# A change to a kernel

A Trainium2 kernel in raw Bass for eight cores. Each change is traced through the code before it is run; then its result is given, and at the end why.

## The inputs

From the reference program:

~~~python
D_MODEL = 1024
BATCH = 1
SEQ = 16384
DEPTH = 1
DEC_BATCH = 128
DEC_SEQ = 8
PAST_LEN = 16384
N_HEADS = 16
N_KV_HEADS = 4
HEAD_DIM = D_MODEL // N_HEADS
GROUP = N_HEADS // N_KV_HEADS
ATTN_WIDTH = N_HEADS * HEAD_DIM
KV_WIDTH = N_KV_HEADS * HEAD_DIM
WINDOW = 128
BLOCK = 128
ROPE_THETA = 10000.0
CONV_WIDTH = D_MODEL
CONV_K = 3
N_META = 16
EPS = 1e-6
NEG_INF = -1e30
IN_SIZES = (ATTN_WIDTH, KV_WIDTH, KV_WIDTH, ATTN_WIDTH,
            CONV_WIDTH, CONV_WIDTH, CONV_WIDTH, CONV_WIDTH, D_MODEL, D_MODEL)
IN_WIDTH = sum(IN_SIZES)
def setup_inputs(seed: int = 0) -> dict:
    key = jax.random.key(seed)
    ks = jax.random.split(key, 16)
    f32 = jnp.float32
    nrm = lambda k, shape, scale=1.0: jax.random.normal(k, shape, f32) * scale
    return {
        'x_prompt': nrm(ks[0], (BATCH, SEQ, D_MODEL)),
        'x_sample': nrm(ks[1], (DEC_BATCH, DEC_SEQ, D_MODEL)),
        'cache_k': nrm(ks[2], (DEPTH, DEC_BATCH, WINDOW, N_KV_HEADS, HEAD_DIM)),
        'cache_v': nrm(ks[3], (DEPTH, DEC_BATCH, WINDOW, N_KV_HEADS, HEAD_DIM)),
        'state_conv': nrm(ks[4], (DEPTH, DEC_BATCH, CONV_K - 1, CONV_WIDTH)),
        'meta_tokens': nrm(ks[5], (N_META, D_MODEL)),
        'norm_w': 1.0 + nrm(ks[6], (DEPTH, D_MODEL), 0.02),
        'w_in': nrm(ks[7], (DEPTH, D_MODEL, IN_WIDTH), D_MODEL ** -0.5),
        'q_norm_w': 1.0 + nrm(ks[8], (DEPTH, HEAD_DIM), 0.02),
        'k_norm_w': 1.0 + nrm(ks[9], (DEPTH, HEAD_DIM), 0.02),
        'sinks': nrm(ks[10], (DEPTH, N_HEADS)),
        'conv_w': nrm(ks[11], (DEPTH, CONV_K, CONV_WIDTH), CONV_K ** -0.5),
        'w_proj_a': nrm(ks[12], (DEPTH, ATTN_WIDTH, D_MODEL), ATTN_WIDTH ** -0.5),
        'w_proj_b': nrm(ks[13], (DEPTH, CONV_WIDTH, D_MODEL), CONV_WIDTH ** -0.5),
        'w_out': nrm(ks[14], (DEPTH, D_MODEL, D_MODEL), D_MODEL ** -0.5),
    }
~~~

## The kernel

This version passes the check below. Parts that the changes do not touch are left out, as marked.

~~~python
import contextlib
import itertools
import numpy as np
import concourse.bass as bass
import concourse.mybir as mybir
from concourse.bass_utils import run_bass_kernel_spmd
F32 = mybir.dt.float32
BF16 = mybir.dt.bfloat16
AF = mybir.ActivationFunctionType
ALU = mybir.AluOpType
AX = mybir.AxisListType
D = 1024
NCORES = 8
NSEQ = 16
EPS = 1e-6
PAST_LEN = 16384
N_META = 16
IN_W = 8704
OFF = {"q": 0, "k": 1024, "v": 1280, "za": 1536, "b": 2560, "c": 3584, "h": 4608,
       "zb": 5632, "ga": 6656, "gb": 7680}
SAMPLE, HALO, NU = 16, 17, 18
TOK = NU * 128
XU = [SAMPLE, HALO] + list(range(16))
NX = len(XU)
QU = [SAMPLE] + list(range(16))
QITEMS = [("kv", u) for u in XU] + [("q0", u) for u in QU] + [("q1", u) for u in QU]
NQ = len(QITEMS)
QLAG = 3
NQB = 4
Q_WEIGHT = {"kv": 1.0, "q0": 2.0, "q1": 2.0}
TILES = [(2048, 128, 130)] + [(t * 512, 512, 512) for t in range(4)]
NB = 8 * len(TILES)
MITEMS = [(j, 1) for j in range(8)] + [(j, t) for j in range(8) for t in range(2, 5)]
NM = len(MITEMS)
CONV_END, M_RATE = 11, 1.6
PRE_J, Q_J = 2, 7
ITEMS = [(0, 0), (0, 1), (1, 0), (1, 1)] + [(j, t) for t in range(2, 5) for j in range(PRE_J)]
ITEMS += [(j, t) for j in range(PRE_J, 8) for t in range(5)]
ITEM = {jt: k for k, jt in enumerate(ITEMS)}
K_PRE, K_Q = PRE_J * 5, Q_J * 5
KINDS = ("c", "h", "zb", "b")
STEPS = [(u, gp) for u in [SAMPLE] + list(range(16)) for gp in range(2)]
NS = len(STEPS)
NF = 2 + 32
LEAD = 3
RING = 8
FA_SHARE = 11
Q_SMALL = 0.6
Q_FULL_TILES = (4 + Q_SMALL) * (Q_J - PRE_J) - 2.2
def fill_of(i):
    f = i + LEAD
    return f if 0 <= f < NF else None
def make_plan():
    plan = []
    due = []
    def add(*ev):
        plan.append(ev)
        for d in list(due):
            d[0] -= 1
            if d[0] <= 0:
                due.remove(d)
                plan.append(d[1])
    def conv(k, e):
        add("B", k, e)
        if k < NB and ITEMS[k][1] == 4 and 4 * ITEMS[k][0] + e not in (26, 27):
            due.append([2, ("W", 4 * ITEMS[k][0] + e + RING)])
    def steps():
        for k in range(NB + (K_Q == NB)):
            for e in range(4 if k < NB else 3):
                yield k, e
    todo = steps()
    plan += [("W", 0), ("W", 1)]
    after = {(0, e): 2 + e for e in range(4)}
    for t in range(2, 5):
        k = ITEM[1, t - 1]
        for n, ke in enumerate(((k - 1, 2), (k - 1, 3), (k, 0), (k, 1))):
            after[ke] = 2 + 4 * (t - 1) + n
    add("X", 0)
    plan += [("W", 2), ("W", 3)]
    add("X", 1)
    for k, e in itertools.islice(todo, 4 * K_PRE):
        conv(k, e)
        if (k, e) in after:
            x = after[k, e]
            add("X", x)
            if x == 3:
                plan += [("W", ch) for ch in range(4, RING)]
            if x in (10, 14):
                add("L", "wq%d" % (x // 4 - 2))
    add("L", "masks")
    t, load, full = 0, 0.0, 0
    weight = [Q_WEIGHT[q[0]] for q in QITEMS] + [1.0] * QLAG
    total = sum(weight)
# ... lines 94 to 108 left out
    def merge():
        for m, (j, t) in enumerate(MITEMS):
            for e in range(4):
                yield "M", m, e
            if m < 8:
                yield "M4", j
    def merged(ev):
        add(*ev)
        if ev[0] == "M4":
            for e in range(4):
                due.append([1 + e, ("W", 32 + 4 * ev[1] + e + RING)])
        elif ev[1] >= 8 and MITEMS[ev[1]][1] == 4 and MITEMS[ev[1]][0] < 6:
            due.append([2, ("W", 64 + 4 * MITEMS[ev[1]][0] + ev[2] + RING)])
    todo_m = merge()
    conv_w = sum(1.0 if ITEMS[k][1] else 0.25 for k in range(K_Q, NB) for _ in range(4))
    conv_rate = conv_w / (CONV_END + LEAD + 1)
    room = 0.0
    for i in range(-LEAD, NS + 3):
        room += conv_rate if i <= CONV_END else M_RATE
        slot = []
# ... lines 129 to 142 left out
        for n, ev in enumerate(slot):
# ... lines 144 to 146 left out
                conv(*ev[1:])
            else:
                merged(ev)
        if len(slot) < 2:
            add("PV", i - 1)
        if i == 5:
            plan.extend([("W", 34), ("W", 35)])
        if i == CONV_END:
            for ke in todo:
                conv(*ke)
    for ev in todo_m:
        if ev[0] == "M" and ev[2] == 0 and ("ALONE",) not in plan:
            plan.append(("ALONE",))
# ... lines 160 to 166 left out
def build_program():
    nc = bass.Bass("TRN2", target_bir_lowering=False)
    def din(name, shape):
        return nc.dram_tensor(name, shape, F32, kind="ExternalInput").ap()
    def dout(name, shape):
        return nc.dram_tensor(name, shape, F32, kind="ExternalOutput").ap()
# ... lines 173 to 200 left out
    BASE = 16512
    R1 = 145600
    R2 = R1 + 13696
    def sb(name, off, shape, dt=F32):
        return nc.alloc_sbuf_tensor_at("s_" + name, shape, dt, offset=BASE + off)
    plan = make_plan()
    M_ALONE = next(ev[1] for ev in plan[plan.index(("ALONE",)):] if ev[0] == "M")
    shared = [ev for ev in plan[:plan.index(("ALONE",))] if ev[0] in ("M", "M4")]
    with contextlib.ExitStack() as st:
        def sem(name):
            return st.enter_context(nc.semaphore("s_" + name))
        pair = [st.enter_context(nc.psum_tensor("p_pair%d" % i, [128, 2, 512], F32)) for i in range(4)]
        def bank(i):
            return pair[i // 2][:, i % 2, :]
        def bank_bf(i, n):
            return bank(i).bitcast(BF16)[:, 0:n * 128].rearrange("p (a b) -> p a b", b=128)
        def conv_bank(k, e):
            return (6, 7, 0, 1)[e] if k < K_Q else (6, 5, 6, 5)[e]
        def merge_bank(*ev):
            if ev in shared:
                return bank((6, 5)[shared.index(ev) % 2])
            return bank(2 * ev[2] + ev[1] % 2)
        XT_BANK, Q_BANK = (4, 5), (2, 3, 4, 5)
        SC, PVO, ZA_BANK = pair[0], pair[1], (4, 7)
        xnT = sb("xnT", 0, [128, 8, TOK], BF16)
# ... lines 226 to 240 left out
        mhalf = sb("mhalf", 110016, [128, 1])
        cpo = sb("cpo", 109856, [128, 8, 2])
        convh = sb("convh", 109920, [128, 8, 3])
        KT = sb("KT", 110592, [128, NU, 2, 128], BF16)
        V65 = sb("V65", 119808, [128, NU, 4, 65], BF16)
        ring = [sb("ring%d" % i, 129216 + 2048 * i, [128, 8, 128], BF16) for i in range(RING)]
        xbuf = [sb("xbuf%d" % i, 80384 + 4096 * i, [128, D]) for i in range(4)]
        xnb = [sb("xnb%d" % i, 96768 + 2048 * i, [128, D], BF16) for i in range(2)]
        nwb = sb("nwb", 100864, [128, D])
        cbuf = sb("cbuf", R1, [128, 520])
        ybuf = sb("ybuf", R1 + 2080, [128, 512])
        gbuf = sb("gbuf", R1 + 4128, [128, 512])
        ubuf = [sb("ubuf%d" % i, R1 + 6176 + 2080 * i, [128, 514]) for i in range(3)]
        us = [sb("us%d" % i, R1 + 12416 + 640 * i, [128, 16, 10]) for i in range(2)]
        cso = stT
        wqkv = [sb("wqkv%d" % i, R2 + 8192 * i, [128, 8, 512], BF16) for i in range(2)]
        rot = sb("rot", R2 + 16384, [128, NU, 2, 64])
        QO = R2 + 25600
# ... lines 259 to 263 left out
        vf = sb("vf", QO + 23552, [128, 256])
        tabk = sb("tabk", 96768, [128, NU, 2, 64])
        wza = [sb("wza%d" % i, R2 + 2048 * i, [128, 8, 128], BF16) for i in range(8)]
        ckT = sb("ckT", R2 + 16384, [128, 2, NSEQ, 128], BF16)
        V65c = sb("V65c", R2 + 24576, [128, NSEQ, 4, 65], BF16)
        za = [sb("za%d" % i, R2 + (32896, 16384)[i], [128, 8, 256]) for i in range(2)]
        za_s = sb("za_s", 129216 + 2 * 2048, [128, 8, 128])
        PT = [sb("PT%d" % i, R2 + 41088 + 4096 * i, [128, 2, 2, 512], BF16) for i in range(2)]
        th = sb("th", R2 + 49280, [128, 512])
        oT = [sb("oT%d" % i, R2 + (16384, 24576)[i // 2] + 1024 * (i % 2), [128, 4, 128], BF16) for i in range(4)]
        onb = [sb("onb%d" % i, R2 + 51328 + 1024 * i, [128, 4, 128], BF16) for i in range(2)]
        mix_s = sb("mix_s", R1 + 8192, [128, 8, 128], BF16)
        mix_0 = sb("mix_0", R1, [128, 8, 512], BF16)
# ... lines 277 to 281 left out
        xo = [sb("xo%d" % i, 110592 + 4096 * i, [128, D]) for i in range(4)]
        xo += [sb("xo%d" % (i + 4), 4096 * i, [128, D]) for i in range(9)]
        NXO = len(xo)
        d_nw, d_cw, d_const, d_rot, d_id, d_copy = sem("nw_full"), sem("convw_full"), sem("const_full"), sem("rot_full"), sem("id_full"), sem("copied")
        d_x = [sem("x%d_full" % i) for i in range(4)]
        d_wq = [sem("wqkv%d_full" % i) for i in range(3)]
        d_ring = [sem("ring%d_full" % i) for i in range(RING)]
        d_ck, d_mask, d_wza, d_wo = sem("cache_full"), sem("masks_full"), sem("wza_full"), sem("wo_full")
        d_kv = {15: sem("kv15_stored"), SAMPLE: sem("kv16_stored")}
        d_conv = sem("conv_stored")
        d_xo = [sem("xo%d_full" % i) for i in range(NXO)]
        d_y = [sem("y%d_stored" % i) for i in range(NXO)]
        s_xsq, s_xln, s_xrt, s_xn, s_xtr, s_xev = (sem("x_squared"), sem("x_mean"), sem("x_rinv"), sem("x_normed"),
# ... lines 295 to 301 left out
        s_cev, s_u, s_y0, s_y1, s_y2, s_y3 = (sem("c_evicted"), sem("u_done"), sem("tap2"), sem("tap1"), sem("tap0"),
                                              sem("conv_b"))
        s_usin, s_car, s_e1, s_e2, s_sz, s_g, s_ob = (sem("state_in"), sem("carried"), sem("zb_exp"), sem("zb_log"),
                                                      sem("zb_sig"), sem("zb_gate"), sem("ob_done"))
        s_cpo, s_cso, s_half = sem("conv_p_out"), sem("conv_s_out"), sem("half_taps")
# ... lines 307 to 314 left out
        def ucol(u):
            return slice(u * 128, (u + 1) * 128)
        def heads(ap, n):
            return ap[:, 0:n * 64].rearrange("p (h d) -> p h d", d=64)
        def halves(ap):
            return ap.rearrange("p (h t d) -> p h t d", t=2, d=32)
        def products(n):
            return tCS[n % 2][:, :, 0:n_heads(n) * 64]
        def n_heads(n):
            return 4 if QITEMS[n][0] == "kv" else 8
        def next_u(k):
            j, t = ITEMS[k]
            return ubuf[ITEM[j, t + 1] % 3]
        def n_carry(k):
            j, t = ITEMS[k]
            return len([i for i in range(ITEM[j, t - 1] + 1) if ITEMS[i][1] in (1, 2, 3)])
        def wait_turned(e, n):
            for i in range(n, max(n - NQB, -1), -1):
                e.wait_ge(d_qT[i % NQB], 16 * (i // NQB + 1))
        def consumed(*ev):
            if ev[0] == "M4":
                return s_ps, ev[1] + 1
            return (s_sa, s_m1, s_sb, s_m2)[ev[2]], ev[1] + 1
        def mix_of(u):
            if u == SAMPLE:
                return mix_s[:]
            return mix_0[:, :, ucol(u)] if u < 4 else mix_1[:, :, ucol(u - 4)]
        def turned(n):
            return oT[n if n < 2 else 2 + n % 2]
        def sync_program(e):
            def load_x(i):
                if i >= 4:
                    e.wait_ge(s_xn, i - 3)
                e.dma_start(out=xbuf[i % 4][:], in_=xin[XU[i] * 128:(XU[i] + 1) * 128, :]).then_inc(d_x[i % 4], 16)
            load_x(0)
            e.dma_start(out=nwb[:], in_=norm_w.unsqueeze(0).broadcast_to([128, D])).then_inc(d_nw, 16)
            load_x(1)
            e.dma_start(out=convw[:], in_=conv_w).then_inc(d_cw, 16)
# ... lines 353 to 356 left out
            for dst, src in ((wqk[:, 0, :], qnw.unsqueeze(0).broadcast_to([128, 64])),
                             (wqk[:, 1, :], knw.unsqueeze(0).broadcast_to([128, 64])),
                             (esink[:], sinks.unsqueeze(0).broadcast_to([128, 16])),
                             (esink_s[:], sinks_s)):
                e.dma_start(out=dst, in_=src).then_inc(d_const, 16)
            for ev in plan:
                if ev[0] == "Q" and NX <= ev[1] < NX + 2 * NSEQ:
# ... lines 364 to 384 left out
            def load_xo(i):
                e.dma_start(out=xo[i % NXO][:], in_=xin[QU[i] * 128:(QU[i] + 1) * 128, :]).then_inc(d_xo[i % NXO], 16)
# ... lines 387 to 406 left out
        def tensor_program(e):
            e.wait_ge(d_id, 16)
            for ev in plan:
                if ev[0] == "X":
                    i = ev[1]
                    e.wait_ge(s_xn, i + 1)
                    if i >= 2:
                        e.wait_ge(s_xev, i - 1)
                    tp = bank_bf(XT_BANK[i % 2], 8)
                    for k in range(8):
                        ins = e.transpose(out=tp[:, k, :], in_=xnb[i % 2][:, k * 128:(k + 1) * 128], identity=ident[:])
                    ins.then_inc(s_xtr, 1)
                elif ev[0] == "B" and ev[1] < NB:
                    _, k, ty = ev
                    j, t = ITEMS[k]
                    c0, w, wh = TILES[t]
                    ch = 4 * j + ty
                    if t == 0:
                        e.wait_ge(d_ring[ch % RING], 16 * (ch // RING + 1))
                    if ty == 0 and k < K_PRE:
                        e.wait_ge(s_xev, 2 + 4 * t)
                    if k == K_Q and ty == 1:
                        e.wait_ge(s_rp, NQ)
                        e.wait_ge(s_ssum, NQ)
                    elif k > K_Q and ty < 2:
                        e.wait_ge((s_g, s_y3)[ty], k)
                    elif k >= K_Q and ty >= 2:
                        e.wait_ge((s_cev, s_u)[ty - 2], k + 1)
                    elif k > 0:
                        e.wait_ge((s_cev, s_u, s_g, s_y3)[ty], k)
                    width = wh if ty < 2 else w
                    o = bank(conv_bank(k, ty))[:, 0:width]
                    for kk in range(8):
                        ins = e.matmul(o, lhsT=ring[ch % RING][:, kk, :], rhs=xnT[:, kk, c0:c0 + width],
                                       start=(kk == 0), stop=(kk == 7))
                    ins.then_inc(s_b[ty], 1)
                elif ev[0] == "Q":
                    t = ev[1]
                    if t < NQ:
                        kind, u = QITEMS[t]
# ... lines 447 to 455 left out
                        for k in range(8):
                            ins = e.matmul(bank(Q_BANK[t % 4]), lhsT=xnT[:, k, ucol(u)], rhs=wqkv[w % 2][:, k, :],
                                           start=(k == 0), stop=(k == 7))
                        ins.then_inc(s_qmm, 1)
                elif ev[0] in ("S0", "S1") and 0 <= ev[1] < NS:
                    i, kb = ev[1], int(ev[0][1])
# ... lines 462 to 503 left out
                elif ev[0] == "PV" and 0 <= ev[1] < NS:
# ... lines 505 to 524 left out
                    else:
                        for g2 in range(2):
                            for c in range(4):
                                for kb in range(2):
                                    ku = u if kb == 1 else (HALO if u == 0 else u - 1)
                                    ins = e.matmul(PVO[:, g2, c * 65:(c + 1) * 65],
                                                   lhsT=pk[kb][:, g2, c * 128:(c + 1) * 128],
                                                   rhs=V65[:, ku, 2 * gp + g2, :], start=(kb == 0), stop=(kb == 1))
                    ins.then_inc(s_pv, 1)
                elif ev[0] == "M4":
                    j = ev[1]
                    g = shared.index(ev)
                    e.wait_ge(*consumed(*shared[g - 2]))
                    for n, src in enumerate((xnT, xnT, qT, obT)):
                        ty = (0, 2, 1, 3)[n]
                        for k in range(8):
                            ins = e.matmul(merge_bank(*ev)[:, n * 128:(n + 1) * 128],
                                           lhsT=ring[(4 * j + ty) % RING][:, k, :], rhs=src[:, k, 2048:2176],
                                           start=(k == 0), stop=(k == 7))
                    ins.then_inc(s_ms, 1)
                elif ev[0] == "M" and ev[1] < NM:
                    _, m, ty = ev
                    j, t = MITEMS[m]
                    c0 = TILES[t][0]
                    ch = (32 if m < 8 else 64) + 4 * j + ty
                    if t < 3:
                        e.wait_ge(d_ring[ch % RING], 16 * (ch // RING + 1))
                    if ty == 1:
                        e.wait_ge(s_gate, 2 + 8 * t)
                    elif ty == 3:
                        e.wait_ge(s_ob, ITEM[7, t] + 1)
                    if ev in shared:
                        g = shared.index(ev)
                        if g >= 2:
                            e.wait_ge(*consumed(*shared[g - 2]))
                        else:
                            e.wait_ge((s_g, s_y3)[g], NB)
                    elif m < M_ALONE + 2:
                        if ty == 0:
# ... lines 564 to 573 left out
                        e.wait_ge(s_m1, m - 1)
                    elif ty == 2:
                        e.wait_ge(s_sb, m - 1)
                    else:
                        e.wait_ge(s_m2, m - 1)
                    for k in range(8):
                        ins = e.matmul(merge_bank(*ev), lhsT=ring[ch % RING][:, k, :],
                                       rhs=(xnT, qT, xnT, obT)[ty][:, k, c0:c0 + 512], start=(k == 0), stop=(k == 7))
                    ins.then_inc((s_ga, s_pa, s_gb, s_pb)[ty], 1)
            e.wait_ge(d_wo, 32)
            e.wait_ge(s_mixs, 8)
            for i in range(17):
                u = QU[i]
                if i >= 5:
                    e.wait_ge(s_mix, NM - 3 + u // 4)
                for h in range(2):
# ... lines 590 to 594 left out
                    for k in range(8):
                        ins = e.matmul(bank(n % 8), lhsT=mix_of(u)[:, k, :], rhs=wo[:, k, h * 512:(h + 1) * 512],
                                       start=(k == 0), stop=(k == 7))
                    ins.then_inc(s_o, 1)
        def scalar_program(e):
            def square_x(i):
                e.wait_ge(d_x[i % 4], 16 * (i // 4 + 1))
                if i >= 2:
                    e.wait_ge(s_xtr, i - 1)
                    e.wait_ge(s_xn, i - 1)
                    e.wait_ge(s_xrt, i - 1)
                e.activation(out=xnb[i % 2][:], in_=xbuf[i % 4][:], func=AF.Square, scale=1.0 / 32,
                             accum_out=ssx[i % 2][:]).then_inc(s_xsq, 1)
# ... lines 608 to 610 left out
            for ev in plan:
                if ev[0] == "X":
                    i = ev[1]
                    e.wait_ge(s_xtr, i + 1)
                    e.copy(out=xnT[:, :, ucol(XU[i])], in_=bank_bf(XT_BANK[i % 2], 8)).then_inc(s_xev, 1)
                    if i == 1:
                        square_x(2)
                    if 1 <= i < NX - 2:
                        square_x(i + 2)
                elif ev[0] == "B" and ev[1] < NB and ev[2] == 0:
# ... lines 621 to 623 left out
                    if t == 0:
                        if k == 0:
                            e.wait_ge(d_cw, 32)
                        elif j >= 2:
                            e.wait_ge(s_y2, ITEM[j - 2, 0] + 1)
                        e.copy(out=us[j % 2][:, :, 0:2], in_=stT[:, 16 * j:16 * j + 16, :]).then_inc(s_usin, 1)
                    if k > 0:
                        e.wait_ge(s_u, k)
                    e.wait_ge(s_b[0], k + 1)
                    e.copy(out=cbuf[:, 0:wh], in_=bank(conv_bank(k, 0))[:, 0:wh]).then_inc(s_cev, 1)
                elif ev[0] == "B" and ev[1] < NB and ev[2] == 2:
                    k = ev[1]
                    j, t = ITEMS[k]
                    w = TILES[t][1]
                    cw = convw if k < K_Q else convh
                    if k > 0:
                        e.wait_ge(s_ob, k)
                        if ITEMS[k - 1][1] in (1, 2, 3):
                            e.wait_ge(s_y2, k)
                            e.copy(out=next_u(k - 1)[:, 0:2], in_=ubuf[(k - 1) % 3][:, 512:514]).then_inc(s_car, 1)
                    z = bank(conv_bank(k, 2))[:, 0:w]
                    if k < K_PRE:
                        e.wait_ge(s_b[2], k + 1)
                        e.activation(out=gbuf[:, 0:w], in_=z, func=AF.Silu).then_inc(s_g, 1)
                    e.wait_ge(s_u, k + 1)
                    if k == K_Q:
                        e.wait_ge(s_half, 1)
                    if t == 0:
                        e.activation(out=ybuf[:, 0:128].rearrange("p (s t) -> p s t", t=8), in_=us[j % 2][:, :, 2:10],
                                     func=AF.Copy, scale=cw[:, j, 2:3]).then_inc(s_y0, 1)
                    else:
                        e.activation(out=ybuf[:], in_=ubuf[k % 3][:, 2:514], func=AF.Copy,
                                     scale=cw[:, j, 2:3]).then_inc(s_y0, 1)
                    if K_PRE <= k < K_Q:
                        e.wait_ge(s_b[2], k + 1)
                        e.activation(out=gbuf[:, 0:w], in_=z, func=AF.Exp, scale=-1.0).then_inc(s_e1, 1)
                        e.wait_ge(s_e1, k - K_PRE + 1)
                        e.activation(out=gbuf[:, 0:w], in_=gbuf[:, 0:w], func=AF.Ln, bias=1.0).then_inc(s_e2, 1)
                        e.wait_ge(s_e2, k - K_PRE + 1)
                        e.activation(out=gbuf[:, 0:w], in_=gbuf[:, 0:w], func=AF.Exp, scale=-1.0).then_inc(s_sz, 1)
                    elif k >= K_Q:
                        e.wait_ge(s_b[2], k + 1)
                        e.activation(out=gbuf[:, 0:w], in_=z, func=AF.Tanh, scale=0.5).then_inc(s_sz, 1)
                    if t == 0:
                        e.wait_ge(s_usin, j + 1)
                        e.copy(out=cso[:, 16 * j:16 * j + 16, :], in_=us[j % 2][:, :, 8:10]).then_inc(s_cso, 1)
                    elif t == 4:
                        e.copy(out=cpo[:, j, :], in_=ubuf[k % 3][:, 512:514]).then_inc(s_cpo, 1)
                elif ev[0] == "Q":
                    t = ev[1]
                    if t == 0:
                        e.preload_act_table_set("natural_log_exp_and_others")
                    if t < NQ:
                        n = t
# ... lines 678 to 681 left out
                        if n >= 2:
                            e.wait_ge(s_ssum, n - 1)
                        e.activation(out=sq[n % 2][:, 0:w], in_=acc[:, 0:w], func=AF.Square).then_inc(s_sq, 1)
                        if kind == "kv":
                            if n == 0:
                                e.wait_ge(s_ones, 1)
                            if u in (15, SAMPLE):
                                if u == 15:
                                    e.wait_ge(d_kv[SAMPLE], 32 * NSEQ)
                                e.copy(out=vf[:], in_=acc[:, 256:512]).then_inc(s_vf, 1)
                            e.copy(out=V65[:, u, :, 0:64],
                                   in_=acc[:, 256:512].rearrange("p (g d) -> p g d", d=64)).then_inc(s_v, 1)
# ... lines 694 to 724 left out
                elif ev[0] == "FB" and fill_of(ev[1]) is not None:
                    f = fill_of(ev[1])
                    e.wait_ge(s_za, f + 1)
                    if f >= 1:
                        e.wait_ge(s_zg, f)
                    e.activation(out=th[:], in_=bank(ZA_BANK[f % 2]), func=AF.Tanh, scale=0.5).then_inc(s_th, 1)
                elif ev[0] == "M4":
                    j = ev[1]
# ... lines 733 to 735 left out
                    e.activation(out=sgs[:].rearrange("p a b -> p (a b)"), in_=merge_bank(*ev)[:, 0:256],
                                 func=AF.Tanh, scale=0.5).then_inc(s_ss, 1)
                elif ev[0] == "M" and ev[1] < NM and ev[2] in (0, 2):
                    _, m, ty = ev
                    if m == 0:
                        e.wait_ge(s_ob, NB)
                    if m >= 2:
                        e.wait_ge(s_mix, m - 1)
                    if ty == 0:
                        e.wait_ge(s_ga, m + 1)
                        e.activation(out=sga[m % 2][:], in_=merge_bank(*ev), func=AF.Tanh, scale=0.5).then_inc(s_sa, 1)
                    else:
                        e.wait_ge(s_gb, m + 1)
                        e.activation(out=sgb[m % 2][:], in_=merge_bank(*ev), func=AF.Tanh, scale=0.5).then_inc(s_sb, 1)
        def vector_program(e):
            def norm_x(i):
                e.wait_ge(s_xrt, i + 1)
                e.scalar_tensor_tensor(out=xnb[i % 2][:], in0=xbuf[i % 4][:], scalar=rsx[i % 2][:, 0:1], in1=nwb[:],
                                       op0=ALU.mult, op1=ALU.mult).then_inc(s_xn, 1)
            def taps_of(k):
                j, t = ITEMS[k]
                if t == 0:
                    return ([us[j % 2][:, :, i:i + 8] for i in range(2)],
                            ybuf[:, 0:128].rearrange("p (s t) -> p s t", t=8))
                return [ubuf[k % 3][:, i:i + 512] for i in range(2)], ybuf[:]
            def mask_scores(i):
                u, _ = STEPS[i]
                p = PT[i % 2]
                e.wait_ge(s_exp, 2 * i + 2)
                if u == SAMPLE:
                    v = p[:, 0, :, :].rearrange("p g (a t) -> p (g a) t", t=8)
                    e.tensor_tensor(out=v, in0=v, in1=cmask[:].unsqueeze(1).broadcast_to([128, 128, 8]), op=ALU.mult)
                    mk = masks[:, 3, :].rearrange("p (s t) -> p s t", t=8).unsqueeze(2).broadcast_to([128, 16, 4, 8])
                    for g2 in range(2):
                        v = p[:, 1, g2, :].rearrange("p (s c t) -> p s c t", c=4, t=8)
                        ins = e.tensor_tensor(out=v, in0=v, in1=mk, op=ALU.mult)
                else:
                    mk = masks[:, 1:3, :][:, ::-1, :] if u == 0 else masks[:, 0:2, :]
                    v = p[:].rearrange("p k g (a t) -> p k (g a) t", t=128)
                    ins = e.tensor_tensor(out=v, in0=v, in1=mk.unsqueeze(2).broadcast_to([128, 2, 8, 128]), op=ALU.mult)
                ins.then_inc(s_msk, 1)
            def taps_w(k):
                return convw if k < K_Q else convh
            def first_tap(k):
                j, t = ITEMS[k]
                tap, yv = taps_of(k)
                e.wait_ge(s_y0, k + 1)
                if t == 0:
                    e.wait_ge(s_usin, j + 1)
                elif t >= 2:
                    e.wait_ge(s_car, n_carry(k))
                e.scalar_tensor_tensor(out=yv, in0=tap[1], scalar=taps_w(k)[:, j, 1:2], in1=yv, op0=ALU.mult,
                                       op1=ALU.add).then_inc(s_y1, 1)
            def last_tap(k):
                tap, yv = taps_of(k)
                e.wait_ge(s_y1, k + 1)
                e.scalar_tensor_tensor(out=yv, in0=tap[0], scalar=taps_w(k)[:, ITEMS[k][0], 0:1], in1=yv,
                                       op0=ALU.mult, op1=ALU.add).then_inc(s_y2, 1)
            def gate_zb(k):
                w = TILES[ITEMS[k][1]][1]
                z = bank(conv_bank(k, 2))[:, 0:w]
                e.wait_ge(s_sz, k - K_PRE + 1)
                if k < K_Q:
                    e.tensor_tensor(out=gbuf[:, 0:w], in0=gbuf[:, 0:w], in1=z, op=ALU.mult).then_inc(s_g, 1)
                else:
                    e.scalar_tensor_tensor(out=gbuf[:, 0:w], in0=gbuf[:, 0:w], scalar=1.0, in1=z, op0=ALU.add,
                                           op1=ALU.mult).then_inc(s_g, 1)
            def times_b(k):
                w = TILES[ITEMS[k][1]][1]
                e.wait_ge(s_b[3], k + 1)
                e.wait_ge(s_y2, k + 1)
                e.tensor_tensor(out=ybuf[:, 0:w], in0=ybuf[:, 0:w], in1=bank(conv_bank(k, 3))[:, 0:w],
                                op=ALU.mult).then_inc(s_y3, 1)
            def gate_conv(k):
                j, t = ITEMS[k]
                c0, w, _ = TILES[t]
                e.wait_ge(s_y3, k + 1)
                e.wait_ge(s_g, k + 1)
                if k == K_PRE:
                    e.wait_ge(s_xtr, NX)
                elif k == ITEM[5, 0]:
                    e.wait_ge(s_rp, NX)
                e.tensor_tensor(out=obT[:, j, c0:c0 + w], in0=ybuf[:, 0:w], in1=gbuf[:, 0:w], op=ALU.mult).then_inc(s_ob, 1)
            def make_u(k):
                j, t = ITEMS[k]
                hp = bank(conv_bank(k, 1))
                e.wait_ge(s_cev, k + 1)
                e.wait_ge(s_b[1], k + 1)
                if k >= 3:
                    e.wait_ge(s_y2, k - 2)
                if t == 0:
                    if k == 0:
                        e.wait_ge(d_cw, 32)
                        e.tensor_scalar(out=convh[:], in0=convw[:], scalar1=0.5, scalar2=None,
                                        op0=ALU.mult).then_inc(s_half, 1)
                    e.tensor_tensor(out=us[j % 2][:, :, 2:10], in0=cbuf[:, 0:128].rearrange("p (s t) -> p s t", t=8),
                                    in1=hp[:, 0:128].rearrange("p (s t) -> p s t", t=8), op=ALU.mult)
                    if k >= 2:
                        e.wait_ge(s_y2, k - 1)
                    e.tensor_tensor(out=next_u(k)[:, 0:2], in0=cbuf[:, 128:130], in1=hp[:, 128:130],
                                    op=ALU.mult).then_inc(s_u, 1)
                else:
                    e.tensor_tensor(out=ubuf[k % 3][:, 2:514], in0=cbuf[:, 0:512], in1=hp, op=ALU.mult).then_inc(s_u, 1)
            def gate_attention(n):
                u, gp = STEPS[n]
                e.wait_ge(d_oT[n % 2], 16 * (n // 2 + 1))
                if u == SAMPLE:
                    e.wait_ge(s_zg, 2)
                    e.tensor_tensor(
                        out=qT[:, 4 * gp:4 * gp + 4, 2048:2176].rearrange("p c (s t) -> p c s t", t=8),
                        in0=turned(n)[:].rearrange("p a b -> p (a b)").rearrange("p (s c t) -> p c s t", c=4, t=8),
                        in1=za_s[:, 4 * gp:4 * gp + 4, :].rearrange("p c (s t) -> p c s t", t=8),
                        op=ALU.mult).then_inc(s_gate, 1)
                else:
                    half = u // 2
                    e.wait_ge(s_zg, 2 + 4 * half + 4)
                    zc = (u % 2) * 128
                    e.tensor_tensor(out=qT[:, 4 * gp:4 * gp + 4, ucol(u)], in0=turned(n)[:],
                                    in1=za[half % 2][:, 4 * gp:4 * gp + 4, zc:zc + 128], op=ALU.mult).then_inc(s_gate, 1)
            def gate_tile(f):
                e.wait_ge(s_th, f + 1)
# ... lines 857 to 866 left out
                e.scalar_tensor_tensor(out=dst, in0=th[:], scalar=1.0, in1=bank(ZA_BANK[f % 2]), op0=ALU.add,
                                       op1=ALU.mult).then_inc(s_zg, 1)
            def gate_a(m):
                e.wait_ge(s_sa, m + 1)
                e.wait_ge(s_pa, m + 1)
                e.scalar_tensor_tensor(out=sga[m % 2][:], in0=sga[m % 2][:], scalar=1.0, in1=merge_bank("M", m, 1),
                                       op0=ALU.add, op1=ALU.mult).then_inc(s_m1, 1)
            def gate_b(m):
                e.wait_ge(s_sb, m + 1)
                e.wait_ge(s_pb, m + 1)
                e.scalar_tensor_tensor(out=sgb[m % 2][:], in0=sgb[m % 2][:], scalar=1.0, in1=merge_bank("M", m, 3),
                                       op0=ALU.add, op1=ALU.mult).then_inc(s_m2, 1)
            def mix(m):
                j, t = MITEMS[m]
                dst = mix_0[:, j, :] if t == 1 else mix_1[:, j, (t - 2) * 512:(t - 1) * 512]
                e.wait_ge(s_m1, m + 1)
                e.wait_ge(s_m2, m + 1)
                e.tensor_tensor(out=dst, in0=sga[m % 2][:], in1=sgb[m % 2][:], op=ALU.add).then_inc(s_mix, 1)
            e.wait_ge(d_nw, 16)
            norm_x(0)
            for ev in plan:
# ... lines 888 to 1001 left out
                elif ev[0] == "PV" and 0 <= ev[1] < NS:
# ... lines 1003 to 1016 left out
                    e.tensor_tensor(out=onb[n % 2][:].rearrange("p c (g d) -> p g c d", d=64), in0=o[:, :, :, 0:64],
                                    in1=dn.unsqueeze(3).broadcast_to([128, 2, 4, 64]), op=ALU.mult).then_inc(s_on, 1)
                elif ev[0] == "M4":
                    gate_b(ev[1])
                    mix(ev[1])
                    e.wait_ge(s_ss, ev[1] + 1)
                    e.scalar_tensor_tensor(out=sgs[:].rearrange("p a b -> p (a b)"),
                                           in0=sgs[:].rearrange("p a b -> p (a b)"), scalar=1.0,
                                           in1=merge_bank(*ev)[:, 256:512], op0=ALU.add, op1=ALU.mult).then_inc(s_ps, 1)
                elif ev[0] == "M":
                    _, m, ty = ev
# ... lines 1028 to 1043 left out
                    xv = xo[i % NXO][:, h * 512:(h + 1) * 512]
                    e.wait_ge(s_o, n + 1)
                    e.scalar_tensor_tensor(out=xv, in0=bank(n % 8), scalar=0.5, in1=xv, op0=ALU.mult,
                                           op1=ALU.add).then_inc(s_ya, 1)
        def gpsimd_program(e):
            def load_w(ch):
                old = ch - RING
                if 0 <= old < 32:
                    e.wait_ge(s_b[old % 4], ITEM[old // 4, 4] + 1)
                elif 32 <= old < 64:
                    e.wait_ge(s_ms, (old - 32) // 4 + 1)
                elif old >= 64:
                    e.wait_ge((s_ga, s_pa, s_gb, s_pb)[old % 4], 8 + 3 * ((old - 64) // 4 + 1))
                if ch in (34, 35):
                    e.wait_ge(s_gate, 2)
                if ch < 4:
                    if ch >= 2:
                        e.wait_ge(s_xn, 1)
                elif ch < RING:
                    e.wait_ge(s_xn, 4)
                src = wb_d[ch] if ch < 32 else wg_d[ch % 32]
                e.dma_start(out=ring[ch % RING][:].rearrange("p k n -> p (k n)"), in_=src).then_inc(d_ring[ch % RING], 16)
            def load_wq(i):
                if i == 2:
                    e.wait_ge(s_qmm, NX)
                else:
                    e.wait_ge(s_xn, (10, 14)[i])
                for h in range(2):
                    e.dma_start(out=wqkv[i % 2][:, 4 * h:4 * h + 4, :],
                                in_=wq_d[i, :, 4 * h:4 * h + 4, :]).then_inc(d_wq[i], 16)
            def load_wza(i):
                e.dma_start(out=wza[i][:].rearrange("p k n -> p (k n)"), in_=wza_d[i]).then_inc(d_wza, 16)
            def root_x(i):
                e.wait_ge(s_xsq, i + 1)
                if i >= 2:
                    e.wait_ge(s_xn, i - 1)
                e.tensor_scalar(out=rsx[i % 2][:], in0=ssx[i % 2][:], scalar1=1.0, scalar2=EPS, op0=ALU.mult,
                                op1=ALU.add).then_inc(s_xln, 1)
                e.wait_ge(s_xln, i + 1)
                e.tensor_tensor(out=rsx[i % 2][:], in0=rsx[i % 2][:], in1=mhalf[:], op=ALU.pow).then_inc(s_xrt, 1)
# ... lines 1084 to 1135 left out
def _rot(pos):
    inv = np.power(np.float32(10000.0), -np.arange(32, dtype=np.float32) * np.float32(2.0 / 64)).astype(np.float32)
    ang = (pos.reshape(-1, 1).astype(np.float32) * inv[None, :]).astype(np.float32)
    c = np.cos(ang.astype(np.float64)).astype(np.float32)
    s = np.sin(ang.astype(np.float64)).astype(np.float32)
    tab = np.stack([np.concatenate([c, c], 1), np.concatenate([s, -s], 1)], 1)
    return np.ascontiguousarray(tab.reshape(NU, 128, 2, 64).transpose(1, 0, 2, 3))
def _halo_order():
    return np.concatenate([[126, 127], np.arange(126)])
# ... lines 1145 to 1164 left out
def _chunks(w, cols):
    w = w[:, cols].reshape(8, 128, len(cols) // 128, 128)
    return np.ascontiguousarray(w.transpose(2, 1, 0, 3)).reshape(-1, 128, 1024)
def _wide(w):
    return np.ascontiguousarray(w.reshape(8, 128, -1).transpose(1, 0, 2))
_PROGRAM = None
# ... lines 1171 to 1220 left out
def kernel(**inputs):
    global _PROGRAM
    in_maps = make_in_maps(**inputs)
    if _PROGRAM is None:
        _PROGRAM = build_program()
# ... lines 1226 to 1239 left out
~~~

## The check

Each version is built for the chip and then run in the instruction-level simulator with its race detector on. The run must end, and the outputs must be finite and agree with the reference within bounds. A version can fail by a data race, a semaphore race, a deadlock, NaN or inf, wrong values, a read of memory that it has not written, or a refusal by the build. The simulator fills memory that was never written with NaN and refuses most reads of bytes that still belong to an earlier tile. The race detector takes semaphore waits and drains, with what follows from them, as order. Queue order serves between TensorE's matmuls and transposes, except in the row-tile case below; on another engine it does not order a compute instruction's write after an earlier compute instruction's read, whatever the distance. It also counts as data races, when nothing orders them, two engines on one PSUM bank and 32-partition quadrant, reads included; two matmuls from different row tiles of one tiling mode into one bank and quadrant; and two Pool instructions in which different Q7 cores both read or both write the same 16 partitions, the cores being counted from each operand's start partition. A wait on an engine's compute instruction covers its earlier compute instructions. Most reads of SBUF or PSUM bytes last written under another tensor's name are refused, padding included.

## Change 1, to the kernel above

~~~diff
--- before.py
+++ after.py
@@ -33,8 +33,8 @@
 MITEMS = [(j, 1) for j in range(8)] + [(j, t) for j in range(8) for t in range(2, 5)]
 NM = len(MITEMS)
 CONV_END, M_RATE = 11, 1.6
-PRE_J, Q_J = 2, 7
-ITEMS = [(0, 0), (0, 1), (1, 0), (1, 1)] + [(j, t) for t in range(2, 5) for j in range(PRE_J)]
+PRE_J, Q_J = 3, 7
+ITEMS = [(0, 0), (0, 1), (1, 0), (1, 1), (2, 0), (2, 1)] + [(j, t) for t in range(2, 5) for j in range(PRE_J)]
 ITEMS += [(j, t) for j in range(PRE_J, 8) for t in range(5)]
 ITEM = {jt: k for k, jt in enumerate(ITEMS)}
 K_PRE, K_Q = PRE_J * 5, Q_J * 5
@@ -43,7 +43,15 @@
 NS = len(STEPS)
 NF = 2 + 32
 LEAD = 3
+LATE_W = (34, 35)
 RING = 8
+NPRE = 4 * PRE_J
+def slot(ch):
+    return ch if ch < NPRE else (ch - NPRE) % RING
+def slot_use(ch):
+    return 1 if ch < NPRE else (ch - NPRE) // RING + (2 if slot(ch) < NPRE else 1)
+def slot_next(ch):
+    return ch + NPRE if ch < RING else None if ch < NPRE else ch + RING
 FA_SHARE = 11
 Q_SMALL = 0.6
 Q_FULL_TILES = (4 + Q_SMALL) * (Q_J - PRE_J) - 2.2
@@ -62,8 +70,10 @@
                 plan.append(d[1])
     def conv(k, e):
         add("B", k, e)
-        if k < NB and ITEMS[k][1] == 4 and 4 * ITEMS[k][0] + e not in (26, 27):
-            due.append([2, ("W", 4 * ITEMS[k][0] + e + RING)])
+        if k < NB and ITEMS[k][1] == 4:
+            new = slot_next(4 * ITEMS[k][0] + e)
+            if new is not None and new not in LATE_W:
+                due.append([2, ("W", new)])
     def steps():
         for k in range(NB + (K_Q == NB)):
             for e in range(4 if k < NB else 3):
@@ -72,7 +82,7 @@
     plan += [("W", 0), ("W", 1)]
     after = {(0, e): 2 + e for e in range(4)}
     for t in range(2, 5):
-        k = ITEM[1, t - 1]
+        k = ITEM[PRE_J - 1, t - 1]
         for n, ke in enumerate(((k - 1, 2), (k - 1, 3), (k, 0), (k, 1))):
             after[ke] = 2 + 4 * (t - 1) + n
     add("X", 0)
@@ -84,7 +94,9 @@
             x = after[k, e]
             add("X", x)
             if x == 3:
-                plan += [("W", ch) for ch in range(4, RING)]
+                plan += [("W", ch) for ch in range(4, 8)]
+            elif x == 5:
+                plan += [("W", ch) for ch in range(8, NPRE)]
             if x in (10, 14):
                 add("L", "wq%d" % (x // 4 - 2))
     add("L", "masks")
@@ -116,9 +128,9 @@
         add(*ev)
         if ev[0] == "M4":
             for e in range(4):
-                due.append([1 + e, ("W", 32 + 4 * ev[1] + e + RING)])
+                due.append([1 + e, ("W", slot_next(32 + 4 * ev[1] + e))])
         elif ev[1] >= 8 and MITEMS[ev[1]][1] == 4 and MITEMS[ev[1]][0] < 6:
-            due.append([2, ("W", 64 + 4 * MITEMS[ev[1]][0] + ev[2] + RING)])
+            due.append([2, ("W", slot_next(64 + 4 * MITEMS[ev[1]][0] + ev[2]))])
     todo_m = merge()
     conv_w = sum(1.0 if ITEMS[k][1] else 0.25 for k in range(K_Q, NB) for _ in range(4))
     conv_rate = conv_w / (CONV_END + LEAD + 1)
@@ -150,7 +162,7 @@
         if len(slot) < 2:
             add("PV", i - 1)
         if i == 5:
-            plan.extend([("W", 34), ("W", 35)])
+            plan.extend([("W", ch) for ch in LATE_W])
         if i == CONV_END:
             for ke in todo:
                 conv(*ke)
@@ -244,6 +256,7 @@
         KT = sb("KT", 110592, [128, NU, 2, 128], BF16)
         V65 = sb("V65", 119808, [128, NU, 4, 65], BF16)
         ring = [sb("ring%d" % i, 129216 + 2048 * i, [128, 8, 128], BF16) for i in range(RING)]
+        ring += [sb("ring%d" % (RING + i), R2 + 29696 + 2048 * i, [128, 8, 128], BF16) for i in range(NPRE - RING)]
         xbuf = [sb("xbuf%d" % i, 80384 + 4096 * i, [128, D]) for i in range(4)]
         xnb = [sb("xnb%d" % i, 96768 + 2048 * i, [128, D], BF16) for i in range(2)]
         nwb = sb("nwb", 100864, [128, D])
@@ -267,7 +280,7 @@
         ckT = sb("ckT", R2 + 16384, [128, 2, NSEQ, 128], BF16)
         V65c = sb("V65c", R2 + 24576, [128, NSEQ, 4, 65], BF16)
         za = [sb("za%d" % i, R2 + (32896, 16384)[i], [128, 8, 256]) for i in range(2)]
-        za_s = sb("za_s", 129216 + 2 * 2048, [128, 8, 128])
+        za_s = sb("za_s", 129216 + 2048 * slot(LATE_W[0]), [128, 8, 128])
         PT = [sb("PT%d" % i, R2 + 41088 + 4096 * i, [128, 2, 2, 512], BF16) for i in range(2)]
         th = sb("th", R2 + 49280, [128, 512])
         oT = [sb("oT%d" % i, R2 + (16384, 24576)[i // 2] + 1024 * (i % 2), [128, 4, 128], BF16) for i in range(4)]
@@ -285,7 +298,7 @@
         d_nw, d_cw, d_const, d_rot, d_id, d_copy = sem("nw_full"), sem("convw_full"), sem("const_full"), sem("rot_full"), sem("id_full"), sem("copied")
         d_x = [sem("x%d_full" % i) for i in range(4)]
         d_wq = [sem("wqkv%d_full" % i) for i in range(3)]
-        d_ring = [sem("ring%d_full" % i) for i in range(RING)]
+        d_ring = [sem("ring%d_full" % i) for i in range(NPRE)]
         d_ck, d_mask, d_wza, d_wo = sem("cache_full"), sem("masks_full"), sem("wza_full"), sem("wo_full")
         d_kv = {15: sem("kv15_stored"), SAMPLE: sem("kv16_stored")}
         d_conv = sem("conv_stored")
@@ -322,9 +335,11 @@
             return tCS[n % 2][:, :, 0:n_heads(n) * 64]
         def n_heads(n):
             return 4 if QITEMS[n][0] == "kv" else 8
+        def u_of(k):
+            return ubuf[ITEMS[k][0] if k < K_PRE else k % 3]
         def next_u(k):
             j, t = ITEMS[k]
-            return ubuf[ITEM[j, t + 1] % 3]
+            return u_of(ITEM[j, t + 1])
         def n_carry(k):
             j, t = ITEMS[k]
             return len([i for i in range(ITEM[j, t - 1] + 1) if ITEMS[i][1] in (1, 2, 3)])
@@ -422,7 +437,7 @@
                     c0, w, wh = TILES[t]
                     ch = 4 * j + ty
                     if t == 0:
-                        e.wait_ge(d_ring[ch % RING], 16 * (ch // RING + 1))
+                        e.wait_ge(d_ring[slot(ch)], 16 * slot_use(ch))
                     if ty == 0 and k < K_PRE:
                         e.wait_ge(s_xev, 2 + 4 * t)
                     if k == K_Q and ty == 1:
@@ -437,7 +452,7 @@
                     width = wh if ty < 2 else w
                     o = bank(conv_bank(k, ty))[:, 0:width]
                     for kk in range(8):
-                        ins = e.matmul(o, lhsT=ring[ch % RING][:, kk, :], rhs=xnT[:, kk, c0:c0 + width],
+                        ins = e.matmul(o, lhsT=ring[slot(ch)][:, kk, :], rhs=xnT[:, kk, c0:c0 + width],
                                        start=(kk == 0), stop=(kk == 7))
                     ins.then_inc(s_b[ty], 1)
                 elif ev[0] == "Q":
@@ -539,7 +554,7 @@
                         ty = (0, 2, 1, 3)[n]
                         for k in range(8):
                             ins = e.matmul(merge_bank(*ev)[:, n * 128:(n + 1) * 128],
-                                           lhsT=ring[(4 * j + ty) % RING][:, k, :], rhs=src[:, k, 2048:2176],
+                                           lhsT=ring[slot(32 + 4 * j + ty)][:, k, :], rhs=src[:, k, 2048:2176],
                                            start=(k == 0), stop=(k == 7))
                     ins.then_inc(s_ms, 1)
                 elif ev[0] == "M" and ev[1] < NM:
@@ -548,7 +563,7 @@
                     c0 = TILES[t][0]
                     ch = (32 if m < 8 else 64) + 4 * j + ty
                     if t < 3:
-                        e.wait_ge(d_ring[ch % RING], 16 * (ch // RING + 1))
+                        e.wait_ge(d_ring[slot(ch)], 16 * slot_use(ch))
                     if ty == 1:
                         e.wait_ge(s_gate, 2 + 8 * t)
                     elif ty == 3:
@@ -577,7 +592,7 @@
                     else:
                         e.wait_ge(s_m2, m - 1)
                     for k in range(8):
-                        ins = e.matmul(merge_bank(*ev), lhsT=ring[ch % RING][:, k, :],
+                        ins = e.matmul(merge_bank(*ev), lhsT=ring[slot(ch)][:, k, :],
                                        rhs=(xnT, qT, xnT, obT)[ty][:, k, c0:c0 + 512], start=(k == 0), stop=(k == 7))
                     ins.then_inc((s_ga, s_pa, s_gb, s_pb)[ty], 1)
             e.wait_ge(d_wo, 32)
@@ -640,7 +655,7 @@
                         e.wait_ge(s_ob, k)
                         if ITEMS[k - 1][1] in (1, 2, 3):
                             e.wait_ge(s_y2, k)
-                            e.copy(out=next_u(k - 1)[:, 0:2], in_=ubuf[(k - 1) % 3][:, 512:514]).then_inc(s_car, 1)
+                            e.copy(out=next_u(k - 1)[:, 0:2], in_=u_of(k - 1)[:, 512:514]).then_inc(s_car, 1)
                     z = bank(conv_bank(k, 2))[:, 0:w]
                     if k < K_PRE:
                         e.wait_ge(s_b[2], k + 1)
@@ -652,7 +667,7 @@
                         e.activation(out=ybuf[:, 0:128].rearrange("p (s t) -> p s t", t=8), in_=us[j % 2][:, :, 2:10],
                                      func=AF.Copy, scale=cw[:, j, 2:3]).then_inc(s_y0, 1)
                     else:
-                        e.activation(out=ybuf[:], in_=ubuf[k % 3][:, 2:514], func=AF.Copy,
+                        e.activation(out=ybuf[:], in_=u_of(k)[:, 2:514], func=AF.Copy,
                                      scale=cw[:, j, 2:3]).then_inc(s_y0, 1)
                     if K_PRE <= k < K_Q:
                         e.wait_ge(s_b[2], k + 1)
@@ -668,7 +683,7 @@
                         e.wait_ge(s_usin, j + 1)
                         e.copy(out=cso[:, 16 * j:16 * j + 16, :], in_=us[j % 2][:, :, 8:10]).then_inc(s_cso, 1)
                     elif t == 4:
-                        e.copy(out=cpo[:, j, :], in_=ubuf[k % 3][:, 512:514]).then_inc(s_cpo, 1)
+                        e.copy(out=cpo[:, j, :], in_=u_of(k)[:, 512:514]).then_inc(s_cpo, 1)
                 elif ev[0] == "Q":
                     t = ev[1]
                     if t == 0:
@@ -757,7 +772,7 @@
                 if t == 0:
                     return ([us[j % 2][:, :, i:i + 8] for i in range(2)],
                             ybuf[:, 0:128].rearrange("p (s t) -> p s t", t=8))
-                return [ubuf[k % 3][:, i:i + 512] for i in range(2)], ybuf[:]
+                return [u_of(k)[:, i:i + 512] for i in range(2)], ybuf[:]
             def mask_scores(i):
                 u, _ = STEPS[i]
                 p = PT[i % 2]
@@ -823,6 +838,8 @@
                 e.wait_ge(s_b[1], k + 1)
                 if k >= 3:
                     e.wait_ge(s_y2, k - 2)
+                if k < K_PRE and t >= 2:
+                    e.wait_ge(s_car, n_carry(k))
                 if t == 0:
                     if k == 0:
                         e.wait_ge(d_cw, 32)
@@ -835,7 +852,7 @@
                     e.tensor_tensor(out=next_u(k)[:, 0:2], in0=cbuf[:, 128:130], in1=hp[:, 128:130],
                                     op=ALU.mult).then_inc(s_u, 1)
                 else:
-                    e.tensor_tensor(out=ubuf[k % 3][:, 2:514], in0=cbuf[:, 0:512], in1=hp, op=ALU.mult).then_inc(s_u, 1)
+                    e.tensor_tensor(out=u_of(k)[:, 2:514], in0=cbuf[:, 0:512], in1=hp, op=ALU.mult).then_inc(s_u, 1)
             def gate_attention(n):
                 u, gp = STEPS[n]
                 e.wait_ge(d_oT[n % 2], 16 * (n // 2 + 1))
@@ -1047,22 +1064,24 @@
                                            op1=ALU.add).then_inc(s_ya, 1)
         def gpsimd_program(e):
             def load_w(ch):
-                old = ch - RING
-                if 0 <= old < 32:
+                old = ch - NPRE if slot(ch) < NPRE and ch - NPRE < RING else ch - RING
+                if ch < NPRE:
+                    pass
+                elif old < 32:
                     e.wait_ge(s_b[old % 4], ITEM[old // 4, 4] + 1)
                 elif 32 <= old < 64:
                     e.wait_ge(s_ms, (old - 32) // 4 + 1)
                 elif old >= 64:
                     e.wait_ge((s_ga, s_pa, s_gb, s_pb)[old % 4], 8 + 3 * ((old - 64) // 4 + 1))
-                if ch in (34, 35):
+                if ch in LATE_W:
                     e.wait_ge(s_gate, 2)
                 if ch < 4:
                     if ch >= 2:
                         e.wait_ge(s_xn, 1)
-                elif ch < RING:
-                    e.wait_ge(s_xn, 4)
+                elif ch < NPRE:
+                    e.wait_ge(s_xn, 4 if ch < 8 else 6)
                 src = wb_d[ch] if ch < 32 else wg_d[ch % 32]
-                e.dma_start(out=ring[ch % RING][:].rearrange("p k n -> p (k n)"), in_=src).then_inc(d_ring[ch % RING], 16)
+                e.dma_start(out=ring[slot(ch)][:].rearrange("p k n -> p (k n)"), in_=src).then_inc(d_ring[slot(ch)], 16)
             def load_wq(i):
                 if i == 2:
                     e.wait_ge(s_qmm, NX)
~~~

### Trace

1. Hunks in order.
 - `PRE_J` 2→3: the first six items become (0,0)…(2,1), then t=2..4 for j=0..2. `K_PRE`=15, and `K_Q` stays 35.
 - `LATE_W`, `NPRE`=12, `slot`, `slot_use`, `slot_next`: the weight slot map.
 - `make_plan`: which W follows which B, X positions set from item (2,t-1), chunks 8..11 after X5.
 - `ring` gains four slots at R2+29696; `za_s` moves to slot(34); `d_ring` gets 12 semaphores.
 - `u_of`/`next_u`: `ubuf[j]` before `K_PRE`.
 - Tensor program: ring indices and `d_ring` thresholds, three places.
 - Scalar and vector: `u_of`, and a new `s_car` wait in `make_u`.
 - `load_w`: predecessor chunk and pacing waits.

2. Slot arithmetic. ch 0..11 take slots 0..11 with use 1. ch 12..19 take slots 0..7 with use 2, ch 20..27 use 3, ch 28..35 use 4, and ch 36 takes slot 0 with use 5. Slot 0 receives 0, 12, 20, 28, 36, so the fifth load matches a wait of 80. The last chunk, 95, is (83)%8=3 with use 12. In `load_w`, ch 12 gives old 0 and ch 20 gives old 12, which are the true earlier tenants. ch 12 waits `s_b[0]` ≥ ITEM[0,4]+1 = 13, the last read of chunk 0. This closes.

3. Is every chunk loaded once? j=0,1 trigger 12..19; j=2 triggers none. j=3..5 trigger 20..31; j=6 triggers 32 and 33, with 34, 35 late; j=7 triggers 36..39. M4 triggers 40..71, and the later M events 72..95. The set is complete. The local list `slot = []` in `make_plan` hides the function `slot`, but the printed lines there call only `slot_next`, which does not call it.

4. `za_s`: slot(34)=6, bytes 141504..145600, exactly slots 6 and 7. Their earlier tenants are 26 and 27 (j=6). Chunks 28..31 now use slots 0..3, and 32, 33 use 4, 5, so `za_s` meets none of them. The loads of 34, 35 wait `s_gate` 2, after both readers of `za_s`. The lines of `gate_tile` that choose its destination are left out; the old slots 2, 3 also held 26, 27, so the order needed is unchanged.

5. Ring slots 8..11 cover R2+29696..37888, that is QO+4096..QO+12288, inside the scratch area of the Q phase. The names there are left out. Their tenants 8..11 are last read by k=14 matmuls, which precede every Q matmul on the tensor queue. A product of a Q result would be ordered by that matmul's semaphore, but the deciding lines are left out.

6. Could the loads of 8..11 block the Pool queue? They wait `s_xn` 6 after X5, as chunks 4..7 wait 4 after X3. Tensor X5 itself waits `s_xn` 6. The placement of `root_x` in `gpsimd_program` is left out; no cycle is visible. k=4 is the first user of 8..11, after them in the plan.

7. `ubuf`. Item k=1 (0,1) fills `ubuf[0]`, and k=6 (0,2) refills it. The carry copies columns 512:514 of `ubuf[0]` to its own 0:2 at scalar B(2,2), after `s_y2` ≥ 2. `make_u(6)` waits `s_y2` ≥ 4 and `s_car` ≥ n_carry(6)=1 (k=1 alone), so the refill follows the carry. A middle item, k=9 (0,3), waits for 4 carries (k=1,3,5,6); the fourth comes at B(7,2). At the boundary, k=15 writes `ubuf[1][:,0:2]` after `s_y2` ≥ 14, past the taps of k=13; k=16 fills the rest after `s_cev` ≥ 17, past the scalar's `cpo` copy of k=13. This closes.

8. `us[0]` is reused by j=2 at k=4. The scalar copy waits `s_y2` ≥ 1, and `make_u(4)` waits `s_cev` 5 and `s_y2` ≥ 2. This closes.

9. `obT` now gains row j=2 before `K_PRE`. `gate_conv` says `if k == K_PRE: e.wait_ge(s_xtr, NX)` and writes `obT[:, j, c0:c0 + w]`. That wait guards the first row beyond the pre phase. It formerly ran before row 2; it now runs before row 3, at k=15. What does row 2 overlay?

10. The declaration of `obT` is left out, so its place is inferred from printed ones. `xnT` takes 8·2304·2 = 36864 bytes at 0. `qT` and `obT` are read to column 2176, so each takes 8·2176·2 = 34816 if compact. Two after `xnT` end at 106496, with `obT` second from 71680. A row is 4352 bytes: rows 0 and 1 end at 71680+8704 = 80384, exactly the printed start of `xbuf`. Row 5 is 93440..97792 and first reaches `tabk` at 96768, which is just where the code waits, `k == ITEM[5, 0]` on `s_rp`. Both guards fit this layout and only with `obT` over the x buffers and `tabk` do they have a purpose. The diff moves neither tensor.

11. Row 2 is therefore 80384..84736: all of `xbuf[0]` and the first 256 bytes of `xbuf[1]`. Item k=4 (2,0) writes columns 2048:2176, bytes 84480..84736, in `xbuf[1]`. Item k=5 (2,1) writes columns 0:512, bytes 80384..81408, in `xbuf[0]`.

12. Are x blocks still moving then? X6..X9 are placed after (4,2), (4,3), (5,0), (5,1), and X10..X17 later still. `xbuf[1]` receives x 1, 5, 9, 13, 17, and `load_x(9)` waits only `s_xn` ≥ 6, `load_x(13)` only `s_xn` ≥ 10. `gate_conv(4)` waits `s_y3` 5 and `s_g` 5, neither of which is itself a wait on a load or `square_x` of a later block. If `norm_x(9)` runs on the vector engine after `gate_conv(4)`, the load of x9 and the obT write are unordered. If it runs before, `load_x(13)` is released by norm 9 and is equally unordered with the write. The same holds for `xbuf[0]` with x 8, 12, 16 at k=5. `square_x` reads are unordered with it as well.

13. Besides the race, an x block overwritten by `obT` would be read by `square_x` as bytes written under another name, and an `obT` row overwritten by a later x would be lost. That is the same fault met later.

14. Forecast: the slot map and `ubuf` accounting hold; row 2 of `obT` losing its guard is the leading fault, resting on the inferred address, which two exact coincidences support. The vector write against the x load should be reported first as a data race, with a refused read of foreign bytes as the nearest alternative.

Verdict before the run: it fails with a data race (chance of passing: 7 in 100).

### Result

The version failed with a data race.

~~~text
RaceCondition: Single-core race (core 0)
WRITE(s_obT_45) without proper synchronization with prior op WRITE(s_xbuf1_82) that updates s_x1_full to 64, but this WRITE only waited on s_x1_full >= 48. The prior op is SDMA packets on HWDGE queue of SP (qSPDynamicHW) engines 0,1,2,3,4,5,6,7,8,9,10,11,12,13,14,15 (#16 on engine 0).
Prior Instruction I-183 :  SP DMACopy out=[dt.float32@s_xbuf1_82_set:[[1024, 128], [1, 1024]]] in=[dt.float32@xin_set+1441792:[[1024, 128], [1, 1024]]] queue=qSPDynamicHW mode=Copy oob_is_err=True cce_op=AluOpType.bypass single_packet=False ant_dge_precooked=True  update:S[s_x1_full]+=16
Current Instruction I-7863 : DVE TensorTensor out=[dt.bfloat16@s_obT_45_set+6400:[[17408, 128], [1, 128]]] in=[dt.float32@s_ybuf_89_set:[[512, 128], [1, 128]], dt.float32@s_gbuf_90_set:[[512, 128], [1, 128]]] op=AluOpType.mult  update:S[s_ob_done]++1
~~~

## Trying a fix

Steps 9 to 12 found this. The message's DVE write into s_obT at element 6400 is row 2 (2 * 2176 = 4352), columns 2048:2176, written by gate_conv(4). S[s_x1_full] reaching 64 marks the fourth load of xbuf[1], x block 13; only 48 was awaited.

~~~diff
--- before.py
+++ after.py
@@ -258,5 +258,5 @@
         ring = [sb("ring%d" % i, 129216 + 2048 * i, [128, 8, 128], BF16) for i in range(RING)]
         ring += [sb("ring%d" % (RING + i), R2 + 29696 + 2048 * i, [128, 8, 128], BF16) for i in range(NPRE - RING)]
-        xbuf = [sb("xbuf%d" % i, 80384 + 4096 * i, [128, D]) for i in range(4)]
+        xbuf = [sb("xbuf%d" % i, (110592 if i < 2 else 80384) + 4096 * i, [128, D]) for i in range(4)]
         xnb = [sb("xnb%d" % i, 96768 + 2048 * i, [128, D], BF16) for i in range(2)]
         nwb = sb("nwb", 100864, [128, D])
~~~

Row 2 of obT, 80384 to 84736, is now clear of every x buffer; rows 3 and up keep the s_xtr guard. xbuf[0] and xbuf[1] take 110592 to 118784, inside KT, which ends at 119808. KT is likely first written from Q results, after all x work, but its writers are left out. An early KT write, or a clash of ring slots 8 to 11 with left-out names, is the remaining risk. Chance of passing: 82 in 100.

The patched version passed the check.

The run confirms that moving `xbuf[0]` and `xbuf[1]` off row 2 of `obT` cures the race; the patched version was not run on a chip. No wait is added and nothing of the change is given up. The new place rests on a guess that the try marks as likely, since the writers of `KT` are left out: the pass shows no early write that the check can see. The ring slots too raised no report.

## Why change 1 failed

The deciding rule, from the check, is that only semaphore waits and drains, with what follows from them, order a compute instruction's later access after a DMA's data; the Trainium skill's DMA page names the DMA's completion semaphore for it. `gate_conv` waits for the x phase only `if k == K_PRE`. With `PRE_J` = 2, row 2 began at k=10 = `K_PRE`, behind `s_xtr` ≥ NX; with 3 it begins at k=4, while that wait stands at 15.

A chip is harmed: scalar X11 follows the `e.wait_ge(s_ob, k)` of B(7,2), and so `gate_conv(4)`; it issues `square_x(13)`, which releases norm 13 and so `load_x(17)`, which overwrites those 256 bytes before the merge reads them. The failing version was not run on a chip.

The trace in hindsight. Steps 9 to 12 decided it. Step 10 inferred the address of `obT`, whose declaration is left out, from printed ones. The message's row stride 17408 = 8·2176 confirms the compact size, and the clash with `xbuf[1]` fits the base 71680.

Two sentences of step 12 are false. The first is "`square_x` reads are unordered with it as well." The write is ordered after the count 48, which in the printed lines only `square_x(9)` waits for, so that read is covered. `square_x(12)` and `square_x(13)` come at scalar X10 and X11, behind the `e.wait_ge(s_ob, k)` of B(7,2), so they follow `gate_conv(4)` and `gate_conv(5)`. The second is "The same holds for `xbuf[0]` with x 8, 12, 16 at k=5." It holds for x 12 alone. `gate_conv(5)` waits `s_g` ≥ 6, which the scalar engine reaches at B(5,2), after `square_x(8)` at X6, so the load of x 8 comes before the write. `load_x(16)` waits `s_xn` ≥ 13, behind `square_x(12)`, so it comes after the write. For the writes at k=4 and k=5, the unordered loads are thus that of x 13 with the write at k=4 and that of x 12 with the write at k=5. Step 5 is also wrong that the names over ring slots 8..11 are all left out: `V65c` (R2+24576..32896) and `za[0]` (R2+32896..41088) are printed and cover those bytes.

Step 12 left open whether `load_x(9)` or `load_x(13)` collides; the result settles it for `load_x(13)`. No run reported step 12's `xbuf[0]` case at k=5, and the patched version moves that buffer too. Step 13's overwritten row follows for x17. Steps 4, 5 and 6 rested partly on left-out lines. The patched version keeps the slot map and the `ubuf` changes, so their doubts raise no report there.

To carry over. When a constant moves work ahead of a phase boundary, recompute which bytes the extra early rows cover, and check that a wait written for the boundary item (here `k == K_PRE`) still precedes the first write over buffers that are still being loaded.
